# A change to a kernel

A Trainium2 kernel in raw Bass. Each change is traced through the code before it is run; then its result is given, and at the end why.

## The inputs

From the reference program:

~~~python
D_MODEL = 1024
BATCH = 1
SEQ = 1024
DEPTH = 2
EPS = 1e-6
D_ATT = D_MODEL // 2
D_HY = D_MODEL - D_ATT
ATT_HEADS = 4
ATT_V_DIM = D_ATT // ATT_HEADS
ATT_QK_DIM = ATT_V_DIM // 2
ROPE_DIM = ATT_QK_DIM // 4
ROPE_THETA = 500000.0
Q_BLOCK = 128
HY_SHORT_CONV = 3
HY_EMB_BANDS = 16
HY_EMB_DIM = 1 + 2 * HY_EMB_BANDS
HY_FILTER_FF = 64
HY_TARGET = 1e-2
HY_FAST_DECAY = 0.3
HY_SLOW_DECAY = 1.5
HY_MIN_DECAY = math.log(HY_TARGET) / HY_SLOW_DECAY
HY_MAX_DECAY = math.log(HY_TARGET) / HY_FAST_DECAY
IN_EVEN = 3 * D_ATT + 3 * D_HY
ML_HEADS = 4
ML_V_DIM = D_MODEL // ML_HEADS
ML_QK_DIM = ML_V_DIM // 2
ML_CHUNK = 128
SHORT_CONV = 3
ML_QK_W = 2 * ML_HEADS * ML_QK_DIM
IN_ODD = ML_QK_W + 2 * D_MODEL + 4 * ML_HEADS
N_GROUPS = 4
EXPERTS_PER_GROUP = 8
N_EXPERTS = N_GROUPS * EXPERTS_PER_GROUP
TOP_K = 2
D_EXPERT = D_MODEL // 2
MOE_BLOCK = 128
N_EVEN = (DEPTH + 1) // 2
N_ODD = DEPTH // 2
kernel_name = 'hybrid_diffattn_hyena_mlstm_hmoe_encoder'
~~~

The reference program's inputs, by name, type and shape:

~~~text
x: float32 [1, 1024, 1024]
mix_norm: float32 [2, 1024]
ffn_norm: float32 [2, 1024]
ev_w_in: float32 [1, 1024, 3072]
ev_q_norm: float32 [1, 64]
ev_k_norm: float32 [1, 64]
ev_lam_q1: float32 [1, 64]
ev_lam_k1: float32 [1, 64]
ev_lam_q2: float32 [1, 64]
ev_lam_k2: float32 [1, 64]
ev_subln: float32 [1, 128]
ev_hy_conv_w: float32 [1, 3, 1536]
ev_hy_conv_b: float32 [1, 1536]
ev_hy_f_w1: float32 [1, 33, 64]
ev_hy_f_b1: float32 [1, 64]
ev_hy_f_freq: float32 [1, 64]
ev_hy_f_w2: float32 [1, 64, 64]
ev_hy_f_b2: float32 [1, 64]
ev_hy_f_w3: float32 [1, 64, 1024]
ev_hy_skip: float32 [1, 512]
ev_w_out: float32 [1, 1024, 1024]
od_w_in: float32 [1, 1024, 3088]
od_conv_w: float32 [1, 3, 1024]
od_conv_b: float32 [1, 1024]
od_gate_b: float32 [1, 16]
od_out_norm: float32 [1, 1024]
od_w_out: float32 [1, 1024, 1024]
moe_wg: float32 [2, 1024, 4]
moe_bg: float32 [2, 4]
moe_we: float32 [2, 1024, 32]
moe_be: float32 [2, 32]
moe_w1: float32 [2, 32, 1024, 512]
moe_w3: float32 [2, 32, 1024, 512]
moe_w2: float32 [2, 32, 512, 1024]
~~~

## The kernel

This version passes the check below. Parts that the changes do not touch are left out, as marked.

~~~python
from contextlib import ExitStack
import numpy as np
import concourse.bass as bass
from concourse import mybir
F32 = mybir.dt.float32
I32 = mybir.dt.int32
ALU = mybir.AluOpType
ACT = mybir.ActivationFunctionType
AX = mybir.AxisListType.X
P = 128
D = 1024
T = 1024
NT = T // P
# ... lines 14 to 16 left out
AH = 4
DK = 64
DV = 128
ROPE = 16
NC = 2 * AH
HC = 512 // P
# ... lines 23 to 33 left out
NE = NG * EG
DE = 512
OVER = 15
NBLK = NE + OVER
# ... lines 38 to 50 left out
def build(nc, I, out):
    ctx = ExitStack()
    with ctx:
# ... lines 54 to 58 left out
        y_filled = nc.alloc_semaphore("y_filled")
# ... lines 60 to 75 left out
        def sb(stack, name, shape, dt=F32):
            return stack.enter_context(nc.sbuf_tensor(name, shape, dt))
        xs = nc.dram_tensor("x_scratch", (T, D), F32).ap()
        xn_d = nc.dram_tensor("xn_scratch", (T, D), F32).ap()
        so_d = nc.dram_tensor("sigmoid_o_scratch", (T, D), F32).ap()
        y_d = nc.dram_tensor("y_scratch", (NBLK * P, D), F32).ap()
        ring = sb(ctx, "ring", [P, RING, 4096])
        ident = sb(ctx, "ident", [P, P])
# ... lines 84 to 89 left out
        psum = ctx.enter_context(nc.psum_tensor("psum", [P, 8, 512], F32))
        def half_chunk(w, c0):
            return w[:, c0:c0 + HALF].rearrange("(k p) c -> p k c", p=P)
        def chunk_src(n):
            if n < S_HY:
                return half_chunk(I["ev_w_in"], 512 * (n - S_ATT))
            if n < S_OUT0:
                return half_chunk(I["ev_w_in"], 1536 + 512 * (2 - (n - S_HY)))
            if n < S_MOE0:
                return half_chunk(I["ev_w_out"], 512 * (n - S_OUT0))
            if S_ML <= n < S_OUT1:
                return half_chunk(I["od_w_in"], 512 * (n - S_ML))
            if S_OUT1 <= n < S_MOE1:
                return half_chunk(I["od_w_out"], 512 * (n - S_OUT1))
            layer, m = (0, n - S_MOE0) if n < S_ML else (1, n - S_MOE1)
            return expert_src(layer, m // 3, m % 3)
        def expert_src(layer, e, c):
            w = I[("moe_w1", "moe_w3", "moe_w2")[c]]
            rows = 1024 if c < 2 else 512
            r0 = (e + layer * NE) * rows
            return w[bass.ds(r0, rows), :].rearrange("(k p) c -> p k c", p=P)
# ... lines 111 to 127 left out
        def start_phase():
            (made,) = take(1)
            with nc.Block() as block:
                @block.sync
                def _(sp):
                    for t, name in ((ident, "c_ident"), (flip, "c_flip"), (ones, "c_ones"), (upper, "c_upper"),
                                    (cap_f, "c_cap_f"), (cap_b, "c_cap_b")):
                        sp.dma_start(t[:], I[name]).then_inc(consts_in, 16)
# ... lines 136 to 146 stand in the diff
            (gain_in, x_lo, x_hi, squared, mean_ok, root_ok, recip_ok, xn_ok, tr_lo, tr_hi, copied_lo,
             copied_hi, stored) = take(13)
            with ExitStack() as st:
                x_all = sb(st, f"x_all{name}", [P, NT, D])
                g_bc = sb(st, f"g_bc{name}", [P, D])
# ... lines 152 to 156 left out
                rows = src.rearrange("(j p) d -> p j d", p=P)
                with nc.Block() as block:
                    @block.sync
                    def _(sp):
                        sp.dma_start(x_all[:, 0:4, :], rows[:, 0:4, :]).then_inc(x_lo, 16)
                        sp.dma_start(x_all[:, 4:8, :], rows[:, 4:8, :]).then_inc(x_hi, 16)
                        sp.dma_start(g_bc[:], gain.partition_broadcast(P)).then_inc(gain_in, 16)
                        if store is not None:
                            for j in range(NT):
                                sp.wait_ge(xn_ok, j + 1)
                                sp.dma_start(store[j * P:(j + 1) * P, :], x_all[:, j, :]).then_inc(stored, 16)
                            sp.wait_ge(stored, 16 * NT)
                    @block.scalar
                    def _(act):
                        for j in range(NT):
# ... lines 172 to 174 left out
                            nc.scalar.activation(sq[:], x_all[:, j, :], ACT.Square,
                                                 accum_out=ss[:, j:j + 1]).then_inc(squared, 1)
                        act.wait_ge(mean_ok, 1)
                        nc.scalar.activation(sd[:], ms[:], ACT.Sqrt).then_inc(root_ok, 1)
                        for j in range(NT):
                            act.wait_ge(tr_lo, j + 1)
                            nc.scalar.copy(xnT[:, 0:4, j * P:(j + 1) * P],
# ... lines 182 to 184 left out
                    def _(dve):
                        def move(j):
                            dve.wait_ge(tr_hi, j + 1)
                            nc.vector.tensor_copy(xnT[:, 4:8, j * P:(j + 1) * P],
                                                  psum[:, 2 * (j % 4) + 1, :].rearrange("p (k t) -> p k t", k=4)
                                                  ).then_inc(copied_hi, 1)
# ... lines 191 to 196 left out
                        for j in range(NT):
# ... lines 198 to 200 left out
                            if j:
                                move(j - 1)
                        move(NT - 1)
                    @block.tensor
                    def _(pe):
                        for j in range(NT):
# ... lines 207 to 210 left out
                            for k in range(KD):
                                last = nc.tensor.transpose(
                                    psum[:, 2 * (j % 4) + k // 4, (k % 4) * P:(k % 4 + 1) * P],
                                    x_all[:, j, k * P:(k + 1) * P], ident[:])
# ... lines 215 to 217 left out
                end_phase()
        @phase
        def attention_project(qkT, v):
            (proj, qk_read, squared, summed, mean_ok, root_ok, normed, turned, qk_moved, v_copied, tab_in,
             chain) = take(12)
# ... lines 223 to 229 stand in the diff
                sin2 = sb(st, "sin2", [P, NT, ROPE])
                STEPS = 2 * NT
                with nc.Block() as block:
                    @block.sync
                    def _(sp):
                        sp.dma_start(gains[:, 0, :], I["ev_q_norm"].partition_broadcast(P)).then_inc(tab_in, 16)
                        sp.dma_start(gains[:, 1, :], I["ev_k_norm"].partition_broadcast(P)).then_inc(tab_in, 16)
                        sp.dma_start(cos2[:], I["c_cos2"]).then_inc(tab_in, 16)
                        sp.dma_start(sin2[:], I["c_sin2"]).then_inc(tab_in, 16)
                        refill(sp, S_ATT, S_HY, proj, NT)
                    @block.tensor
                    def _(pe):
                        def turn(i):
                            pe.wait_ge(normed, i + 1)
                            if i >= 2:
# ... lines 245 to 251 stand in the diff
                            if j == 0:
                                chunk_wait(pe, S_ATT + c)
                            if i >= 4:
                                if i - 4 < STEPS:
                                    pe.wait_ge(qk_read, i - 3)
                                else:
                                    pe.wait_ge(v_copied, i - 3 - STEPS)
                            for k in range(KD):
# ... lines 260 to 267 stand in the diff
                            act.wait_ge(turned, i + 1)
                            c, j = divmod(i, NT)
                            nc.scalar.copy(qkT[:, c, :, j * P:(j + 1) * P],
                                           psum[:, 4 + i % 2, :].rearrange("p (h t) -> p h t", h=AH)
                                           ).then_inc(qk_moved, 1)
                        for i in range(STEPS):
                            act.wait_ge(proj, i + 1)
                            if i >= 2:
                                act.wait_ge(summed, i - 1)
                            nc.scalar.activation(sq[:, i % 2, :], psum[:, i % 4, :], ACT.Square).then_inc(squared, 1)
# ... lines 278 to 302 stand in the diff
                            ).then_inc(qk_read, 1)
                            dve.wait_ge(qk_read, i + 1)
                            n = did(nc.vector.tensor_tensor(
                                q, q, gains[:, c, :].unsqueeze(1).broadcast_to([P, NC, DK]), ALU.mult))
                            dve.wait_ge(chain, n)
# ... lines 308 to 321 left out
                        for i in range(STEPS):
                            dve.wait_ge(squared, i + 1)
                            nc.vector.tensor_reduce(
                                stat[:, 2, i % 2, :], sq[:, i % 2, :].rearrange("p (n d) -> p n d", d=DK), AX, ALU.add
                            ).then_inc(summed, 1)
                            dve.wait_ge(summed, i + 1)
                            nc.vector.tensor_scalar(stat[:, 0, i % 2, :], stat[:, 2, i % 2, :], 1.0 / DK, EPS,
                                                    ALU.mult, ALU.add).then_inc(mean_ok, 1)
                            if i:
                                normalise(i - 1)
                        normalise(STEPS - 1)
# ... lines 333 to 345 stand in the diff
                lam = sb(st, "lam", [P, 4, DK])
# ... lines 347 to 392 stand in the diff
                        dve.wait_ge(lam_in, 64)
                        n = did(nc.vector.tensor_tensor(lp[:], lam[:, 0:2, :], lam[:, 2:4, :], ALU.mult))
                        dve.wait_ge(chain, n)
                        nc.vector.tensor_reduce(ls[:, 0:2], lp[:], AX, ALU.add).then_inc(lam_ok, 1)
                        dve.wait_ge(lam_ok, 2)
                        n = did(nc.vector.tensor_tensor(ls[:, 0:1], ls[:, 3:4], ls[:, 2:3], ALU.subtract))
                        dve.wait_ge(chain, n)
# ... lines 400 to 405 stand in the diff
                            n = did(nc.vector.reciprocal(r[:, b, :], l[:, b, :]))
                            dve.wait_ge(chain, n)
                            n = did(nc.vector.tensor_tensor(r[:, b, 1:2], r[:, b, 1:2], ls[:, 1:2], ALU.mult))
                            dve.wait_ge(chain, n)
# ... lines 410 to 471 stand in the diff
        def head_norm(name, o, heads, width, gain, post, gate, yT):
            (gain_in, gate_in0, gate_in1, squared, summed, mean_ok, root_ok, scaled, turned, copied,
             chain) = take(11)
            gate_in = (gate_in0, gate_in1)
            W = heads * width
            banks = W // 512
            with ExitStack() as st:
# ... lines 479 to 483 left out
                with nc.Block() as block:
                    @block.sync
                    def _(sp):
                        sp.dma_start(g_bc[:].rearrange("p (h w) -> p h w", w=gain.shape[-1]),
                                     gain.partition_broadcast(P)).then_inc(gain_in, 16)
                        if gate is not None:
                            for j in range(NT):
                                if j >= 2:
                                    sp.wait_ge(scaled, j - 1)
                                sp.dma_start(gt[:, j % 2, :], gate[j * P:(j + 1) * P, :]
                                             ).then_inc(gate_in[j % 2], 16)
                    @block.scalar
                    def _(act):
                        for j in range(NT):
                            if j >= 2:
                                act.wait_ge(summed, j - 1)
# ... lines 500 to 502 left out
                        for j in range(NT):
                            for b in range(banks):
                                act.wait_ge(turned, j * banks + b + 1)
                                nc.scalar.copy(yT[:, 4 * b:4 * b + 4, j * P:(j + 1) * P],
# ... lines 507 to 509 left out
                    def _(dve):
                        did = Tally(chain)
                        for j in range(NT):
                            dve.wait_ge(squared, j + 1)
                            nc.vector.tensor_reduce(ss[:, j, :], sq[:, j % 2, :].rearrange("p (h w) -> p h w", h=heads),
                                                    AX, ALU.add).then_inc(summed, 1)
                        dve.wait_ge(summed, NT)
# ... lines 517 to 523 left out
                        for j in range(NT):
                            for h in range(heads):
                                cols = slice(h * width, (h + 1) * width)
# ... lines 527 to 539 left out
                    def _(pe):
                        for j in range(NT):
                            pe.wait_ge(scaled, j + 1)
                            for b in range(banks):
# ... lines 544 to 546 left out
                                for k in range(4):
                                    last = nc.tensor.transpose(psum[:, n % 4, k * P:(k + 1) * P],
                                                               o[:, j, (4 * b + k) * P:(4 * b + k + 1) * P], ident[:])
                                last.then_inc(turned, 1)
                end_phase()
        @phase
        def out_phase(name, yT, s0, xsrc, xdst):
            (x_in, proj, added, stored) = take(4)
            with ExitStack() as st:
                x_all = sb(st, f"x_res{name}", [P, NT, D])
                rows = xsrc.rearrange("(j p) d -> p j d", p=P)
                dst = xdst.rearrange("(j p) d -> p j d", p=P)
                STEPS = 2 * NT
                with nc.Block() as block:
                    @block.sync
                    def _(sp):
                        sp.dma_start(x_all[:], rows).then_inc(x_in, 16)
                        refill(sp, s0, s0 + 2, proj, NT)
                    @block.scalar
                    def _(act):
                        for i in range(STEPS):
                            c, j = divmod(i, NT)
                            act.wait_ge(added, i + 1)
                            act.dma_start(dst[:, j, c * 512:(c + 1) * 512], x_all[:, j, c * 512:(c + 1) * 512]
                                             ).then_inc(stored, 16)
                        act.wait_ge(stored, 16 * STEPS)
                    @block.tensor
                    def _(pe):
                        for i in range(STEPS):
                            c, j = divmod(i, NT)
# ... lines 577 to 585 left out
                    def _(dve):
                        dve.wait_ge(x_in, 16)
                        for i in range(STEPS):
                            c, j = divmod(i, NT)
                            dve.wait_ge(proj, i + 1)
                            xp = x_all[:, j, c * 512:(c + 1) * 512]
                            nc.vector.tensor_tensor(xp, xp, psum[:, i % 8, :], ALU.add).then_inc(added, 1)
                end_phase()
        @phase
        def hyena_project(z, yT):
            (proj, padded, convolved, weights_in, edges, chain) = take(6)
            with ExitStack() as st:
# ... lines 598 to 601 left out
                STEPS = 3 * HC
                with nc.Block() as block:
                    @block.sync
                    def _(sp):
                        sp.dma_start(cw[:], I["hy_conv_w"]).then_inc(weights_in, 16)
                        sp.dma_start(cb[:], I["hy_conv_b"]).then_inc(weights_in, 16)
                        refill(sp, S_HY, S_OUT0, proj, HC)
                    @block.tensor
                    def _(pe):
                        for i in range(STEPS):
                            c, ct = divmod(i, HC)
# ... lines 613 to 616 left out
                            for half in range(2):
                                for k in range(KD):
                                    last = nc.tensor.matmul(psum[:, 2 * (i % 4) + half, :],
                                                            wide(S_HY + c)[:, k, ct * P:(ct + 1) * P],
                                                            xnT[:, k, half * 512:(half + 1) * 512],
# ... lines 622 to 624 left out
                    def _(act):
                        for i in range(STEPS):
                            act.wait_ge(proj, i + 1)
                            if i >= 2:
                                act.wait_ge(convolved, i - 1)
                            nc.scalar.copy(up[:, i % 2, 1:T + 1],
                                           psum[:, 2 * (i % 4):2 * (i % 4) + 2, :].rearrange("p a b -> p (a b)")
                                           ).then_inc(padded, 1)
                    @block.vector
                    def _(dve):
# ... lines 635 to 639 left out
                        for i in range(STEPS):
                            c, ct = divmod(i, HC)
# ... lines 642 to 659 left out
        def hyena_filter(z, zT, hs, hd, hinv):
            (tab_in, lin, argued, waved, filt, decayed, mixed, normed, turned, moved, skipped, chain,
             row_ok, summed, patched) = take(15)
            with ExitStack() as st:
# ... lines 664 to 683 left out
                with nc.Block() as block:
                    @block.sync
                    def _(sp):
                        for t, src in ((zp[:], I["c_positions"]), (w1[:], I["hy_w1"]), (w2[:], I["hy_w2"]),
                                       (w3[:], I["hy_w3"]), (fb[:], I["hy_fb"]), (tneg[:], I["c_tneg"]),
                                       (delta[:], I["c_delta"].partition_broadcast(P)), (skip[:], I["hy_skip"])):
                            sp.dma_start(t, src).then_inc(tab_in, 16)
                    @block.tensor
                    def _(pe):
                        def layer(w, x):
                            for half in range(2):
                                last = nc.tensor.matmul(psum[0:FF, half, :], w[:], x[:, half * 512:(half + 1) * 512],
                                                        start=True, stop=True)
                            last.then_inc(lin, 1)
                        def turn(n):
                            par, mt = divmod(n, NF)
                            if n >= 4:
                                pe.wait_ge(moved, n - 3)
                            for ct in range(HC):
                                t0 = par + 2 * mt * P
                                last = nc.tensor.transpose(psum[:, 4 + n % 4, ct * P:(ct + 1) * P],
                                                           z[:, ct, t0:t0 + 2 * P - 1:2], ident[:])
                            last.then_inc(turned, 1)
                        pe.wait_ge(tab_in, 16 * 8)
                        layer(w1, zp)
                        for n in range(4):
                            turn(n)
# ... lines 711 to 722 left out
                        for n in range(NT):
                            par, mt = divmod(n, NF)
                            t0 = par + 2 * mt * P
                            if n >= 2:
                                pe.wait_ge(summed, n - 1)
# ... lines 728 to 740 left out
                    def _(pool_e):
                        pool_e.wait_ge(patched, 2)
                        nc.gpsimd.memset(ab[0:1, 0, 1, :], 0.0).then_inc(mixed, 1)
                    @block.scalar
                    def _(act):
                        def size(n):
                            b = n % 2
                            act.wait_ge(summed, n + 1)
# ... lines 749 to 761 left out
                        for k in range(2):
                            act.wait_ge(argued, k + 1)
                            nc.scalar.activation(hdn[:], arg[:], ACT.Sin).then_inc(waved, 1)
                            for n in range(4 * k, 4 * k + 4):
                                act.wait_ge(turned, n + 1)
                                nc.scalar.copy(zT[:, n, :], psum[:, 4 + n % 4, :]).then_inc(moved, 1)
                        for ct in range(HC):
                            act.wait_ge(turned, NT)
                            nc.scalar.activation(z[:, ct, :], z[:, ct, :], ACT.Copy, scale=skip[:, ct:ct + 1]
                                                 ).then_inc(skipped, 1)
                        for n in range(NT):
                            if n >= 2:
                                act.wait_ge(summed, n - 1)
# ... lines 775 to 780 left out
                    def _(dve):
# ... lines 782 to 800 left out
                        for n in range(NT):
# ... lines 802 to 809 left out
                            nc.vector.tensor_tensor(hd[:, n, :], hf[:, b, :], hb[:, b, :], ALU.subtract).then_inc(summed, 1)
# ... lines 811 to 816 left out
        def hyena_forward(zT, hs, hd, Z):
# ... lines 818 to 820 left out
            with ExitStack() as st:
# ... lines 822 to 825 left out
                with nc.Block() as block:
                    @block.sync
                    def _(sp):
                        for n in range(PIECES):
                            if n >= BUFS:
                                sp.wait_ge(used, n - BUFS + 1)
                            sp.dma_start(tab[:, n % BUFS, :, :], I["c_dft"][n // 4, :, n % 4, :, :]
                                         ).then_inc(piece_ins[n % BUFS], 16)
# ... lines 834 to 862 left out
                    def _(act):
                        for n in range(PIECES):
                            act.wait_ge(zed, n + 1)
                            nc.scalar.copy(Z[:, n % 4, n // 4, :], psum[:, n % 4, :]).then_inc(copied, 1)
# ... lines 867 to 911 left out
        def hyena_inverse(z, Z, hinv, yT):
            (tab_a, tab_b, back, added, gated) = take(5)
            with ExitStack() as st:
                y = sb(st, "hy_y", [P, 2, 512])
                itab = xnT[:].rearrange("p k t -> p (k t)").rearrange("p (s k m) -> p s k m", s=4, k=NF)
                with nc.Block() as block:
                    @block.sync
                    def _(sp):
                        for par, got in ((0, tab_a), (1, tab_b)):
                            for s in (par, 2 + par):
                                sp.dma_start(itab[:, s, :, :], I["c_idft"][s]).then_inc(got, 16)
                    @block.tensor
                    def _(pe):
                        for i in range(2 * HC):
                            par, ct = divmod(i, HC)
                            pe.wait_ge(tab_b if par else tab_a, 32)
                            for n, (s, kt) in enumerate([(s, kt) for s in (par, 2 + par) for kt in range(NF)]):
                                last = nc.tensor.matmul(psum[:, i, :], Z[:, s, kt, ct * P:(ct + 1) * P],
                                                        itab[:, s, kt, :], start=(n == 0), stop=(n == 2 * NF - 1))
                            last.then_inc(back, 1)
# ... lines 932 to 944 left out
        def router(layer, row_of, gates, slots, ctrl):
            (tab_in, logit_ok, shifted, expd, picked, placed, marked, listed, chain) = take(9)
            with ExitStack() as st:
# ... lines 948 to 992 left out
                with nc.Block() as block:
                    @block.sync
                    def _(sp):
                        for dst, src in ((wr, I["r_w"][layer]), (br, I["r_b"][layer].partition_broadcast(P)),
                                         (cst, I["c_router"].partition_broadcast(P)), (tok, I["c_tok"])):
                            sp.dma_start(dst[:], src).then_inc(tab_in, 16)
                        sp.wait_ge(y_filled, 16 * (OVER * P // 640))
# ... lines 1000 to 1018 left out
                    def _(act):
                        act.wait_ge(shifted, 1)
                        nc.scalar.activation(ex[:], ex[:], ACT.Exp).then_inc(expd, 1)
                    @block.vector
                    def _(dve):
# ... lines 1024 to 1027 left out
                        def rows(a, n):
# ... lines 1029 to 1060 left out
                        dve.wait_ge(expd, 1)
# ... lines 1062 to 1124 left out
        def experts(layer, slots):
# ... lines 1126 to 1130 left out
            with ExitStack() as st:
# ... lines 1132 to 1150 left out
                with nc.Block() as block:
                    @block.sync
                    def _(sp):
                        def one(i, b, e, first, last):
# ... lines 1155 to 1165 left out
                            sp.dma_start(y_d[bass.ds(e * P, P), :], y[:, b, :]).then_inc(put[b], 16)
# ... lines 1167 to 1233 left out
                    def _(act):
                        def move_x(b, e):
                            act.wait_ge(x_lo, e + 1)
                            nc.scalar.copy(xgT[:, b, 0:4, :], quarter(0)).then_inc(xt_lo, 1)
                        def one(i, b, e, first, last):
# ... lines 1239 to 1247 left out
                            nc.scalar.copy(y[:, b, 0:512], psum[:, 5, :]).then_inc(ye_lo, 1)
# ... lines 1249 to 1275 left out
        def overflow(layer, slots, ctrl):
# ... lines 1277 to 1279 left out
            with ExitStack() as st:
# ... lines 1281 to 1298 left out
                with nc.Block() as block:
                    @block.sync
                    def _(sp):
                        def one(i):
# ... lines 1303 to 1309 left out
                            sp.dma_start(y_d[bass.ds((i + NE) * P, P), :], y[:]).then_inc(put, 16)
# ... lines 1311 to 1354 left out
                    def _(act):
                        def one(i):
                            act.wait_ge(x_turned, i + 1)
                            nc.scalar.copy(xgT[:, 0:4, :], quarter(0)).then_inc(xt_lo, 1)
                            act.wait_ge(h_ok, i + 1)
                            nc.scalar.activation(act_h[:], psum[:, 2, :], ACT.Silu).then_inc(silu_ok, 1)
                            act.wait_ge(y_ok, i + 1)
                            nc.scalar.copy(y[:, 0:512], psum[:, 5, :]).then_inc(ye_lo, 1)
                        run(act, one)
# ... lines 1364 to 1377 left out
        def combine(layer, row_of, gates, dst):
            (x_in, first_ok, done, stored) = take(4)
            got, got_base = gather_in, list(gathered)
            with ExitStack() as st:
# ... lines 1382 to 1384 left out
                rows = xs.rearrange("(j p) d -> p j d", p=P)
                drows = dst.rearrange("(j p) d -> p j d", p=P)
                with nc.Block() as block:
                    @block.sync
                    def _(sp):
                        sp.dma_start(x_all[:], rows).then_inc(x_in, 16)
                        for j in range(NT):
                            sp.wait_ge(done, j + 1)
                            sp.dma_start(drows[:, j, :], x_all[:, j, :]).then_inc(stored, 16)
                        sp.wait_ge(stored, 16 * NT)
# ... lines 1395 to 1433 left out
        def ml_project(qkT, kn, vA, G):
# ... lines 1435 to 1437 left out
            with ExitStack() as st:
# ... lines 1439 to 1446 left out
                with nc.Block() as block:
                    @block.sync
                    def _(sp):
                        sp.dma_start(cw[:], I["ml_conv_w"]).then_inc(weights_in, 16)
                        sp.dma_start(cb[:], I["ml_conv_b"]).then_inc(weights_in, 16)
                        sp.dma_start(gw[:], I["ml_gate_w"]).then_inc(weights_in, 16)
                        for c in range(6):
                            sp.wait_ge(proj, 4 * (c + 1) if c < 2 else 8 * c)
                            load_chunk(sp, S_ML + c + RING)
# ... lines 1456 to 1492 left out
                    def _(act):
                        def silu(i):
                            act.wait_ge(convolved, i + 1)
                            nc.scalar.activation(qkT[:, i, :], acc[:, i % 2, :], ACT.Silu).then_inc(silued, 1)
# ... lines 1497 to 1506 left out
                        for s in range(END):
# ... lines 1508 to 1521 left out
                            else:
                                nc.scalar.copy(G[:, j, :], bank[:, 0:4 * GROWS]).then_inc(evac, 1)
# ... lines 1524 to 1551 left out
        def ml_gates(G, cols, colb, apr):
            (bias_in, rows_ok, shifted, sized, expd, logd, ready, powered, turned, moved, flipped, diag_ok,
             chain) = take(13)
            with ExitStack() as st:
# ... lines 1556 to 1564 left out
                with nc.Block() as block:
                    @block.sync
                    def _(sp):
                        sp.dma_start(gb[:], I["ml_gate_b"]).then_inc(bias_in, 16)
                    @block.tensor
                    def _(pe):
# ... lines 1571 to 1586 left out
                        last.then_inc(turned, 1)
# ... lines 1588 to 1595 left out
                    def _(act):
# ... lines 1597 to 1599 left out
                        nc.scalar.activation(KW, KW, ACT.Exp, scale=-1.0).then_inc(expd, 1)
                        act.wait_ge(expd, 1)
                        nc.scalar.activation(KW, KW, ACT.Ln, bias=1.0).then_inc(logd, 1)
                        act.wait_ge(shifted, 2)
                        nc.scalar.activation(ap[:], ap[:], ACT.Exp).then_inc(expd, 1)
                        nc.scalar.activation(WI, WI, ACT.Exp).then_inc(powered, 1)
                        nc.scalar.activation(ENM, ENM, ACT.Exp, scale=-1.0).then_inc(powered, 1)
                        nc.scalar.activation(KW, KW, ACT.Exp).then_inc(powered, 1)
                    @block.vector
                    def _(dve):
# ... lines 1610 to 1642 left out
                        dve.wait_ge(expd, 2)
# ... lines 1644 to 1646 left out
                        dve.wait_ge(turned, 1)
# ... lines 1648 to 1661 left out
        def ml_scan(qkT, kn, vA, cols, colb, apr, hs):
            (s_ok, qc_ok, v_ok, cc_ok, e_ok, w_ok, scw_ok, t_ok, num_ok, h_ok, c_ok, kw_ok, den_ok,
             chain) = take(14)
            with ExitStack() as st:
                C = sb(st, "ml_state", [P, 2 * MH, MVA])
                e0 = sb(st, "ml_exponent", [P, 2, P])
                wT = sb(st, "ml_weight", [P, 2, P])
# ... lines 1669 to 1681 left out
                with nc.Block() as block:
                    @block.tensor
                    def _(pe):
                        def scores(u):
# ... lines 1686 to 1699 left out
                        def values(u):
# ... lines 1701 to 1719 left out
                    def _(act):
# ... lines 1721 to 1728 left out
                        for u in range(UNITS):
# ... lines 1730 to 1732 left out
                            nc.scalar.activation(wT[:, u % 2, :], e0[:, u % 2, :], ACT.Exp).then_inc(w_ok, 1)
                            inter(u)
                    @block.gpsimd
                    def _(pool_e):
                        for u in range(STATED):
                            c, d, h, gi, n, col = unit(u)
                            if u >= 2:
                                pool_e.wait_ge(cc_ok, u - 1)
                            nc.gpsimd.tensor_scalar(kw[:, u % 2, :], kn[:, n, h * P:(h + 1) * P], col(3), None,
                                                    ALU.mult).then_inc(kw_ok, 1)
# ... lines 1743 to 1808 left out
        with ExitStack() as mixer:
            yT = sb(mixer, "yT", [P, KD, T])
            with ExitStack() as att:
                qkT = sb(att, "qkT", [P, 2, AH, T])
# ... lines 1813 to 1832 left out
        with ExitStack() as ml:
            qkT = sb(ml, "ml_qkT", [P, 8, T])
# ... lines 1835 to 1851 left out
                def _(sp):
                    for n in range(RING):
                        sp.wait_ge(chunk_in[n], 16 * issued[n])
# ... lines 1855 to 1949 left out
~~~

## The check

Each version is built for the chip and then run in the instruction-level simulator with its race detector on. The run must end, and the outputs must be finite and agree with the reference within bounds. A version can fail by a data race, a semaphore race, a deadlock, NaN or inf, wrong values, a read of memory that it has not written, or a refusal by the build. The simulator fills memory that was never written with NaN and refuses most reads of bytes that still belong to an earlier tile. The race detector takes semaphore waits and drains, with what follows from them, as order. Queue order serves between TensorE's matmuls and transposes, except in the row-tile case below; on another engine it does not order a compute instruction's write after an earlier compute instruction's read, whatever the distance. It also counts as data races, when nothing orders them, two engines on one PSUM bank and 32-partition quadrant, reads included; two matmuls from different row tiles of one tiling mode into one bank and quadrant; and two Pool instructions in which different Q7 cores both read or both write the same 16 partitions, the cores being counted from each operand's start partition. A wait on an engine's compute instruction covers its earlier compute instructions. Most reads of SBUF or PSUM bytes last written under another tensor's name are refused, padding included.

## Change 1, to the kernel above

~~~diff
--- before.py
+++ after.py
@@ -136,11 +136,6 @@
                     for n in range(RING):
                         load_chunk(sp, n)
                     sp.wait_ge(consts_in, 6 * 16)
-                @block.scalar
-                def _(act):
-                    for n in range(OVER * P // 640):
-                        act.dma_start(y_d[NE * P + 640 * n:NE * P + 640 * (n + 1), :], I["x"][0:640, :]
-                                      ).then_inc(y_filled, 16)
             end_phase()
         @phase
         def norm_phase(name, src, gain, store):
@@ -223,7 +218,7 @@
             with ExitStack() as st:
                 sq = sb(st, "sq_qk", [P, 2, 512])
                 stat = sb(st, "stat_qk", [P, 3, 2, NC])
-                qn = sb(st, "qn", [P, 2, 512])
+                qn = sb(st, "qn", [P, 3, 512])
                 rot = sb(st, "rot", [P, NC, ROPE])
                 gains = sb(st, "qk_gains", [P, 2, DK])
                 cos2 = sb(st, "cos2", [P, NT, ROPE])
@@ -245,7 +240,7 @@
                                 pe.wait_ge(qk_moved, i - 1)
                             for h in range(AH):
                                 last = nc.tensor.transpose(psum[:, 4 + i % 2, h * P:(h + 1) * P],
-                                                           qn[:, i % 2, h * P:(h + 1) * P], ident[:])
+                                                           qn[:, i % 3, h * P:(h + 1) * P], ident[:])
                             last.then_inc(turned, 1)
                         for i in range(3 * NT):
                             c, j = divmod(i, NT)
@@ -260,8 +255,8 @@
                                 last = nc.tensor.matmul(psum[:, i % 4, :], xnT[:, k, j * P:(j + 1) * P],
                                                         wide(S_ATT + c)[:, k, :], start=(k == 0), stop=(k == KD - 1))
                             last.then_inc(proj, 1)
-                            if 1 <= i <= STEPS:
-                                turn(i - 1)
+                            if 2 <= i <= STEPS + 1:
+                                turn(i - 2)
                     @block.scalar
                     def _(act):
                         def move(i):
@@ -278,25 +273,25 @@
                             act.wait_ge(mean_ok, i + 1)
                             nc.scalar.activation(stat[:, 1, i % 2, :], stat[:, 0, i % 2, :], ACT.Sqrt,
                                                  scale=(64.0 if i < NT else 1.0)).then_inc(root_ok, 1)
-                            if i >= 2:
-                                move(i - 2)
-                        move(STEPS - 2)
+                            if i >= 3:
+                                move(i - 3)
+                        move(STEPS - 3)
                         for j in range(NT):
                             act.wait_ge(proj, STEPS + j + 1)
                             nc.scalar.copy(v[:, j, :], psum[:, (STEPS + j) % 4, :]).then_inc(v_copied, 1)
-                            if j == 0:
-                                move(STEPS - 1)
+                            if j < 2:
+                                move(STEPS - 2 + j)
                     @block.vector
                     def _(dve):
                         did = Tally(chain)
                         def normalise(i):
                             c, j = divmod(i, NT)
-                            q = qn[:, i % 2, :].rearrange("p (n d) -> p n d", d=DK)
+                            q = qn[:, i % 3, :].rearrange("p (n d) -> p n d", d=DK)
                             dve.wait_ge(root_ok, i + 1)
                             n = did(nc.vector.reciprocal(stat[:, 2, i % 2, :], stat[:, 1, i % 2, :]))
                             dve.wait_ge(chain, n)
-                            if i >= 2:
-                                dve.wait_ge(turned, i - 1)
+                            if i >= 3:
+                                dve.wait_ge(turned, i - 2)
                             nc.vector.tensor_tensor(
                                 q, psum[:, i % 4, :].rearrange("p (n d) -> p n d", d=DK),
                                 stat[:, 2, i % 2, :].unsqueeze(2).broadcast_to([P, NC, DK]), ALU.mult
@@ -333,13 +328,12 @@
                 end_phase()
         @phase
         def attention(qkT, v, o):
-            (scored, maxed, max_neg, expd, comb, turned, wt_lo, wt_hi, summed, o_copied, lam_in, lam_ok,
+            (scored, max_neg, expd, comb, turned_lo, turned_hi, wt_lo, wt_hi, summed, o_copied, lam_in, lam_ok,
              chain) = take(13)
             with ExitStack() as st:
                 pr = sb(st, "probs", [P, 2, 2, T])
                 w = sb(st, "attn_w", [P, 2, T])
                 wT = sb(st, "attn_wT", [P, 2, NT, P])
-                mx = sb(st, "row_max", [P, 2, 2])
                 nmx = sb(st, "neg_max", [P, 2, 2])
                 l = sb(st, "row_sum", [P, 2, 2])
                 r = sb(st, "row_recip", [P, 2, 2])
@@ -347,46 +341,66 @@
                 lp = sb(st, "lam_prod", [P, 2, DK])
                 ls = sb(st, "lam_sum", [P, 4])
                 STEPS = AH * NT
+                LAG = 2
+                TB, OB = 6, 7
+                def pair(u):
+                    b = 2 * (u % 3)
+                    return psum[:, b:b + 2, :].rearrange("p a b -> p (a b)")
                 with nc.Block() as block:
                     @block.sync
                     def _(sp):
                         for n, name in enumerate(("ev_lam_q1", "ev_lam_q2", "ev_lam_k1", "ev_lam_k2")):
                             sp.dma_start(lam[:, n, :], I[name].partition_broadcast(P)).then_inc(lam_in, 16)
+                        for n in range(OVER * P // 640):
+                            sp.dma_start(y_d[NE * P + 640 * n:NE * P + 640 * (n + 1), :], I["x"][0:640, :]
+                                         ).then_inc(y_filled, 16)
                     @block.tensor
                     def _(pe):
+                        def scores(u):
+                            i, c = divmod(u, 2)
+                            h, j = divmod(i, NT)
+                            if u >= 3:
+                                pe.wait_ge(expd, u - 2)
+                            rows = slice(c * DK, (c + 1) * DK)
+                            for half in range(2):
+                                last = nc.tensor.matmul(psum[:, 2 * (u % 3) + half, :],
+                                                        qkT[rows, 0, h, j * P:(j + 1) * P],
+                                                        qkT[rows, 1, h, half * 512:(half + 1) * 512],
+                                                        start=True, stop=True)
+                            last.then_inc(scored, 1)
+                        def turn(i, half):
+                            if half == 0:
+                                pe.wait_ge(comb, i + 1)
+                                if i:
+                                    pe.wait_ge(wt_hi, i)
+                            else:
+                                pe.wait_ge(wt_lo, i + 1)
+                            for k in range(4):
+                                last = nc.tensor.transpose(psum[:, TB, k * P:(k + 1) * P],
+                                                           w[:, i % 2, (4 * half + k) * P:(4 * half + k + 1) * P],
+                                                           ident[:])
+                            last.then_inc(turned_hi if half else turned_lo, 1)
                         def values(i):
                             h, j = divmod(i, NT)
-                            pe.wait_ge(comb, i + 1)
-                            if i:
-                                pe.wait_ge(wt_lo, i)
-                                pe.wait_ge(wt_hi, i)
-                            for k in range(NT):
-                                last = nc.tensor.transpose(psum[:, 4 + k // 4, (k % 4) * P:(k % 4 + 1) * P],
-                                                           w[:, i % 2, k * P:(k + 1) * P], ident[:])
-                            last.then_inc(turned, 1)
-                            pe.wait_ge(wt_lo, i + 1)
                             pe.wait_ge(wt_hi, i + 1)
                             if i >= 2:
                                 pe.wait_ge(o_copied, i - 1)
                             for k in range(NT):
-                                last = nc.tensor.matmul(psum[:, 6 + i % 2, 0:DV], wT[:, i % 2, k, :],
+                                last = nc.tensor.matmul(psum[:, OB, (i % 2) * DV:(i % 2 + 1) * DV], wT[:, i % 2, k, :],
                                                         v[:, k, h * DV:(h + 1) * DV], start=(k == 0), stop=(k == NT - 1))
                             last.then_inc(summed, 1)
-                        for i in range(STEPS):
-                            h, j = divmod(i, NT)
-                            if i:
-                                pe.wait_ge(expd, 2 * i)
-                            for half in range(2):
-                                for c in range(2):
-                                    rows = slice(c * DK, (c + 1) * DK)
-                                    last = nc.tensor.matmul(psum[:, 2 * c + half, :],
-                                                            qkT[rows, 0, h, j * P:(j + 1) * P],
-                                                            qkT[rows, 1, h, half * 512:(half + 1) * 512],
-                                                            start=True, stop=True)
-                            last.then_inc(scored, 1)
-                            if i:
-                                values(i - 1)
-                        values(STEPS - 1)
+                        for i in range(STEPS + LAG):
+                            late = i - LAG
+                            if late >= 0:
+                                turn(late, 0)
+                            if i < STEPS:
+                                scores(2 * i)
+                            if late >= 0:
+                                turn(late, 1)
+                            if i < STEPS:
+                                scores(2 * i + 1)
+                            if late >= 0:
+                                values(late)
                     @block.vector
                     def _(dve):
                         did = Tally(chain)
@@ -400,6 +414,13 @@
                         lam_init = 0.8 - 0.6
                         n = did(nc.vector.tensor_scalar(ls[:, 1:2], ls[:, 0:1], -lam_init, None, ALU.add))
                         dve.wait_ge(chain, n)
+                        def row_max(u):
+                            i, c = divmod(u, 2)
+                            dve.wait_ge(scored, u + 1)
+                            if u >= 4:
+                                dve.wait_ge(expd, u - 3)
+                            nc.vector.tensor_reduce(nmx[:, i % 2, c:c + 1], pair(u), AX, ALU.max, negate=True
+                                                    ).then_inc(max_neg, 1)
                         def combine(i):
                             b = i % 2
                             dve.wait_ge(expd, 2 * i + 2)
@@ -410,62 +431,56 @@
                             n = did(nc.vector.tensor_scalar(pr[:, b, 1, :], pr[:, b, 1, :], r[:, b, 1:2], None, ALU.mult))
                             dve.wait_ge(chain, n)
                             if i >= 2:
-                                dve.wait_ge(turned, i - 1)
+                                dve.wait_ge(turned_hi, i - 1)
                             nc.vector.scalar_tensor_tensor(out=w[:, b, :], in0=pr[:, b, 0, :], scalar=r[:, b, 0:1],
                                                            in1=pr[:, b, 1, :], op0=ALU.mult, op1=ALU.add
                                                            ).then_inc(comb, 1)
                         def move(i):
-                            dve.wait_ge(turned, i + 1)
+                            dve.wait_ge(turned_hi, i + 1)
                             if i >= 2:
                                 dve.wait_ge(summed, i - 1)
-                            nc.vector.tensor_copy(wT[:, i % 2, 4:8, :].rearrange("p k t -> p (k t)"), psum[:, 5, :]
+                            nc.vector.tensor_copy(wT[:, i % 2, 4:8, :].rearrange("p k t -> p (k t)"), psum[:, TB, :]
                                                   ).then_inc(wt_hi, 1)
-                        for i in range(STEPS):
-                            dve.wait_ge(scored, i + 1)
-                            if i >= 2:
-                                dve.wait_ge(max_neg, i - 1)
-                            for c in range(2):
-                                n = did(nc.vector.tensor_reduce(
-                                    mx[:, i % 2, c:c + 1], psum[:, 2 * c:2 * c + 2, :].rearrange("p a b -> p (a b)"),
-                                    AX, ALU.max))
-                            dve.wait_ge(chain, n)
-                            if i >= 2:
-                                dve.wait_ge(expd, 2 * i - 2)
-                            nc.vector.tensor_scalar(nmx[:, i % 2, :], mx[:, i % 2, :], -1.0, None, ALU.mult
-                                                    ).then_inc(max_neg, 1)
-                            if i:
-                                move(i - 1)
-                            combine(i)
-                        move(STEPS - 1)
+                        for i in range(STEPS + LAG):
+                            if i < STEPS:
+                                row_max(2 * i)
+                            if 1 <= i <= STEPS:
+                                combine(i - 1)
+                            if i >= LAG:
+                                move(i - LAG)
+                            if i < STEPS:
+                                row_max(2 * i + 1)
                     @block.scalar
                     def _(act):
                         act.wait_ge(lam_ok, 1)
                         nc.scalar.activation(ls[:, 2:4], ls[:, 0:2], ACT.Exp).then_inc(lam_ok, 1)
+                        def expo(u):
+                            i, c = divmod(u, 2)
+                            act.wait_ge(max_neg, u + 1)
+                            if i >= 2:
+                                act.wait_ge(comb, i - 1)
+                            nc.scalar.activation(pr[:, i % 2, c, :], pair(u), ACT.Exp, bias=nmx[:, i % 2, c:c + 1],
+                                                 accum_out=l[:, i % 2, c:c + 1]).then_inc(expd, 1)
                         def move(i):
-                            act.wait_ge(turned, i + 1)
+                            act.wait_ge(turned_lo, i + 1)
                             if i >= 2:
                                 act.wait_ge(summed, i - 1)
-                            nc.scalar.copy(wT[:, i % 2, 0:4, :].rearrange("p k t -> p (k t)"), psum[:, 4, :]
+                            nc.scalar.copy(wT[:, i % 2, 0:4, :].rearrange("p k t -> p (k t)"), psum[:, TB, :]
                                            ).then_inc(wt_lo, 1)
                         def keep(i):
                             h, j = divmod(i, NT)
                             act.wait_ge(summed, i + 1)
-                            nc.scalar.copy(o[:, j, h * DV:(h + 1) * DV], psum[:, 6 + i % 2, 0:DV]).then_inc(o_copied, 1)
-                        for i in range(STEPS):
-                            act.wait_ge(max_neg, i + 1)
-                            if i >= 2:
-                                act.wait_ge(comb, i - 1)
-                            for c in range(2):
-                                nc.scalar.activation(pr[:, i % 2, c, :],
-                                                     psum[:, 2 * c:2 * c + 2, :].rearrange("p a b -> p (a b)"), ACT.Exp,
-                                                     bias=nmx[:, i % 2, c:c + 1], accum_out=l[:, i % 2, c:c + 1]
-                                                     ).then_inc(expd, 1)
-                            if i:
-                                move(i - 1)
-                            if i >= 2:
-                                keep(i - 2)
-                        move(STEPS - 1)
-                        keep(STEPS - 2)
+                            nc.scalar.copy(o[:, j, h * DV:(h + 1) * DV], psum[:, OB, (i % 2) * DV:(i % 2 + 1) * DV]
+                                           ).then_inc(o_copied, 1)
+                        for i in range(STEPS + LAG):
+                            if i >= LAG:
+                                move(i - LAG)
+                            if i < STEPS:
+                                expo(2 * i)
+                            if i >= LAG + 1:
+                                keep(i - LAG - 1)
+                            if i < STEPS:
+                                expo(2 * i + 1)
                         keep(STEPS - 1)
                 end_phase()
         @phase
~~~

### Trace

1. The hunks, in order.
   - Start phase: three ACT DMAs into `y_d` rows from `NE * P`, on `y_filled`, go.
   - `attention_project`: `qn` gets three slots. `turn` moves from step i-1 to i-2, ACT `move` from i-2 to i-3, and the tail moves change. `normalise` waits `turned` i-2 from i=3.
   - `attention`: new semaphore list, `mx` gone. Scores go per unit u into bank pair `2 * (u % 3)` (banks 0-5), transposes into bank 6 in two halves, outputs into bank 7 as two 128-column halves.
   - The `y_filled` DMAs reappear on sync. `row_max` negates directly into `nmx`. PE, DVE and ACT loops run with `LAG` 2.

2. `y_filled`: OVER*P/640 = 1920/640 = 3 DMAs, 48 increments. `router` waits `16 * (OVER * P // 640)` = 48, the complete total, and all three carry 16. The writer now sits in the attention phase, still before the router. Closed by that full-count wait.

3. `qn` slots in `attention_project`. `normalise(3)` writes slot 0, last read by `turn(0)`; it waits `turned` ≥ 1, which `turn(0)` gives. `normalise(15)` waits `turned` 14, that is `turn(13)`, which PE issues at i=15. Fits.

4. Could the project phase lock up? PE i=2 runs `turn(0)`, waiting `normed` 1. DVE `normalise(0)` runs at its i=1 and needs `root_ok` 1 and, of PE, only matmuls 0 and 1. PE i=15 runs `turn(13)`, needing `qk_moved` 12, so `move(11)`, which ACT issues at i=14. At the tail, ACT does `move(13)`, `v` copy 0 (proj 17), `move(14)` (turned 15, from PE i=16), `v` copy 1 (proj 18), `move(15)` (turned 16, from PE i=17). PE i=20 needs `v_copied` 1. No cycle. Bank 4+t%2 is rewritten only after `qk_moved` t-1, so after `move(t-2)`.

5. `take(13)`: scored, max_neg, expd, comb, turned_lo, turned_hi, wt_lo, wt_hi, summed, o_copied, lam_in, lam_ok, chain make 13.

6. Score banks. `scores(u)` waits `expd` u-2 for u≥3, so `expo(u-3)` has finished with the same pair. `row_max(u-3)` finished earlier, since `expo` waits `max_neg`. u=3 reuses banks 0,1 after `expo(0)`. Consecutive units use different row halves of the array (`c * DK`) but different banks, and units three apart are separated by `expd`. The Trainium skill's rule against different row tiles in one bank is met.

7. `nmx`, `pr`, `l`. `row_max(4)` rewrites the cell of `expo(0)` and waits `expd` 1. `expo(4)` (i=2) rewrites `pr[:,0,0,:]` and `l` after `comb` 1, the finish of `combine(0)`. `combine` waits `expd` 2i+2 before reading. `w` slot b is rewritten after `turned_hi` i-1, the second half of the transposes of i-2, which also covers the first half. All closed by the printed waits. `tensor_reduce` reads PSUM as its single input, which VectorE may do.

8. Attention deadlock. PE i=2: `turn(0,0)` needs `comb` 1; DVE i=1 gives it after `expd` 2. `scores(4)` needs `expd` 2. ACT i=2 does `move(0)` on `turned_lo` 1, giving `wt_lo` 1. PE `turn(0,1)` follows, then `scores(5)` on `expd` 3, then `values(0)` on `wt_hi` 1. DVE i=2 does `row_max(4)`, `combine(1)` (expd 4, from ACT i=1), `move(0)`, `row_max(5)`. Nothing circles. Last trips i=32, 33 only drain turns, values, moves and keeps, ending in `keep(31)` on `summed` 32.

9. Bank 6. `turn(i,0)` waits `wt_hi` i, so DVE's read of the previous second half is over; ACT's previous read ended before `turn(i-1,1)`. `turn(i,1)` waits `wt_lo` i+1, so ACT has finished the first half. Two readers, one writer, fully alternating. DVE's `move(i)` read waits `turned_hi`, and ACT's next read needs `turned_lo` i+2, behind `wt_hi` i+1. Holds.

10. Bank 7. PE writes `psum[:, OB, (i % 2) * DV:(i % 2 + 1) * DV]`; ACT `keep(i)` reads the same form. Before, the slots were banks 6 and 7; now both halves are one bank, on all four quadrants. The guard is unchanged: `if i >= 2: pe.wait_ge(o_copied, i - 1)`, that is `keep(i-2)` done. Question: is `keep(i-1)` done, or kept off, when `values(i)` writes the other half?

11. Take i=1. `values(1)` at PE i=3 waits `wt_hi` 2 and nothing on `o_copied`. Its ancestors: `wt_hi` 2 comes from DVE `move(1)`, which needs `turned_hi` 2, hence `wt_lo` 2, ACT `move(1)`. ACT i=3 runs `move(1)`, `expo(6)`, `keep(0)`, `expo(7)`: `keep(0)` comes after `move(1)`. PE's own `scores(7)` needs `expd` 5, `expo(4)`, from ACT i=2. DVE `combine(2)` needs `expd` 6, also ACT i=2. None reaches `keep(0)`. In the other direction, `keep(0)` waits only `summed` 1, from `values(0)`, so it does not follow `values(1)` either.

12. A middle trip, i=10: `values(10)` waits `o_copied` 9 (`keep(8)`); `keep(9)` sits in ACT i=12 after `move(10)` and `expo(24)`, while PE i=12 may already be past `wt_hi` 11. The last, `values(31)` against `keep(30)`, has the same gap. So TensorE writes bank 7 while ScalarE may read it, with nothing ordering them. The Trainium skill's PSUM page states that a different address in the same bank and quadrant still collides, reads included; disjoint columns give no shelter. The data from `values(i-1)` is complete, so `start` on the other half does not damage the sum; the fault is the collision.

13. `wT` closes by `summed` i-1 in both moves before rewriting the slot.

14. Forecast: the project phase, bank 6 and the score pairs look ordered, and no hang precedes. The unordered pair `values(i)` / `keep(i-1)` in bank 7 exists on every schedule as a missing order, first at i=1, and should be reported as a data race by bank.

Verdict before the run: it fails with a data race (chance of passing: 4 in 100).

### Result

The version failed with a data race.

~~~text
PsumBankConflict: PSUM bank conflict (core 0): PE WRITE(psum) and the earlier Activation READ(psum) both use PSUM bank 7, partitions 0-31, and nothing orders them: the earlier instruction is Activation instruction #84 and engine PE is only synchronized with Activation instructions through #82.
Prior Instruction I-2518 : ACT TensorCopy wait:S[phase_sem8]>=1 out=[dt.float32@yT_set+4096:[[8192, 128], [1, 128]]] in=[dt.float32@psum_set+3584:[[4096, 128], [1, 128]]]  update:S[phase_sem9]++1
Current Instruction I-1107 :  PE Matmult wait:S[phase_sem7]>=2 out=[dt.float32@psum_set+3712:[[4096, 128], [1, 128]]] in=[dt.float32@v_att_set:[[4096, 128], [1, 128]], dt.float32@attn_wT_set+1024:[[2048, 128], [1, 128]]] start_tensor_calc=True stop_tensor_calc=False tile_size=(128, 128) tile_position=(0, 0) 
~~~

## Trying a fix

Steps 10 to 12 found it. The read waits `phase_sem8` (`summed`) >= 1 at +3584: `keep(0)`. The write waits `phase_sem7` (`wt_hi`) >= 2 at +3712: `values(1)`. PE covers #82, `move(1)`, not #84. `values(i)` must wait for `keep(i-1)`.

~~~diff
--- before.py
+++ after.py
@@ -384,6 +384,6 @@
                             h, j = divmod(i, NT)
                             pe.wait_ge(wt_hi, i + 1)
-                            if i >= 2:
-                                pe.wait_ge(o_copied, i - 1)
+                            if i:
+                                pe.wait_ge(o_copied, i)
                             for k in range(NT):
                                 last = nc.tensor.matmul(psum[:, OB, (i % 2) * DV:(i % 2 + 1) * DV], wT[:, i % 2, k, :],
~~~

`values(i)` now starts after `keep(i-1)`, and `keep(i)` already follows `values(i)` through `summed`, so bank 7 alternates. The new risk is a deadlock: `keep(i-1)` sits in ACT trip i+2 behind `move(i)` and `expo(2*i+4)`, whose `turn(i, 0)` and `scores(2*i+4)` PE issues earlier in that trip. `keep(30)` likewise precedes `values(31)`. No space or count changes. What remains is a fault hidden in left-out lines or later phases. Chance of passing: 92 in 100.

The patched version passed the check.

The run confirms that `values(i)` behind `keep(i-1)` removes the conflict and that the feared deadlock does not occur in the simulator; the patched version was not run on a chip. The patch cures the fault. It gives up the overlap of `values(i)` with `keep(i-1)` and, where ACT's trip i+2 has one, with `expo(2*i+4)`, which stands before that `keep` in ACT's order and which `values(i)` did not have to follow before. Two output banks would serve too, but banks 0 to 5 hold scores and `TB` takes 6, so none is free.

## Why change 1 failed

Engines collide by PSUM bank and quadrant, disjoint columns included; the rule comes from the check's text and the Trainium skill's PSUM page. Before the change the slots were `psum[:, 6 + i % 2, 0:DV]`, two banks, so a wait counted per slot was enough. By that page a chip would be harmed if the accesses overlap: an error and mostly wrong data for the reader (not run).

The trace in hindsight. The forecast before the run was right, and steps 10 to 12 decided it.

Step 8 is false where it says "Last trips i=32, 33 only drain turns, values, moves and keeps": with `STEPS` 32, `if 1 <= i <= STEPS: combine(i - 1)` still runs `combine(31)` at i = 32. Its `expd` 64 comes from ACT's trip i = 31, and `turn(31,0)` needs it at PE's i = 33, so no cycle follows.

Step 3 is false where it says that `normalise(15)` waits `turned` 14: `dve.wait_ge(turned, i - 2)` gives 13, that is `turn(12)`, which PE issues at i = 14 and which is the last reader of slot 0 before that write, so the slot is still safe. The patched version's pass agrees with steps 4 and 8 on lock-up, for the simulator.

To carry over. When a change packs two alternating PSUM slots into one bank on the same quadrants, recheck every wait that was counted per slot: one engine's write of one half and the other engine's read of the other half must now be ordered, whichever of the two comes first.
